# A change to a kernel

A Trainium2 kernel in raw Bass. Each change is traced through the code before it is run; then its result is given, and at the end why.

## The inputs

From the reference program:

~~~python
D_MODEL = 1024
BATCH = 1
SEQ = 512
DEPTH = 1
PLE_DIM = 256
NSA_HEADS = 8
NSA_KV_GROUPS = 2
NSA_REP = NSA_HEADS // NSA_KV_GROUPS
NSA_HEAD_DIM = 64
NSA_WIDTH = NSA_HEADS * NSA_HEAD_DIM
CMP_BLOCK = 32
CMP_STRIDE = 16
SEL_BLOCK = 64
N_SEL = 16
WINDOW = 512
SEL_Q_CHUNK = 16
MLA_HEADS = 8
Q_LORA = 256
KV_LORA = 128
QK_NOPE = 64
QK_ROPE = 32
V_DIM = 64
MLA_WIDTH = MLA_HEADS * V_DIM
ROPE_THETA = 10000.0
MAX_POS_OFFSET = 4096
D_FF = 2816
CONV_WIDTH = 3
Q_BLOCK = 128
EPS = 1e-6
NEG = -1e30
BIG = 1e9
IN_SIZES = (NSA_WIDTH, 6 * NSA_KV_GROUPS * NSA_HEAD_DIM, 3 * NSA_HEADS, Q_LORA, KV_LORA, QK_ROPE, 2 * D_MODEL)
N_IN = NSA_WIDTH + 6 * NSA_KV_GROUPS * NSA_HEAD_DIM + 3 * NSA_HEADS + Q_LORA + KV_LORA + QK_ROPE + 2 * D_MODEL
DEPTH_2 = 2
CHUNK = 64
N_A = DEPTH_2 // 2
N_B = DEPTH_2 - N_A
HGRN_EXPAND = 128
HGRN_HEADS = D_MODEL // 128
HGRN_FDIM = HGRN_HEADS * HGRN_EXPAND
HGRN_VDIM = D_MODEL // HGRN_HEADS
DIFF_HEADS = D_MODEL // 128
REL_BUCKETS = 32
def setup_inputs(seed=0):
    out = dict(first_inputs(seed))
    for name, value in second_inputs(seed + 1).items():
        if name != "x":
            out[name + "_2"] = value
    return out
def setup_inputs(seed=0):
    import zlib
    import numpy as np
    out = dict(_drawn_inputs(seed))
    spreads = {}
    factors = {'nsa_pos_k': 7.295,
     'nsa_ck_b1': 23.104,
     'nsa_cv_b1': 3.869,
     'mla_g_q': 3.298,
     'b_conv': 3.005,
     'b_norm_pre_2': 5.26,
     'b_norm_post_2': 2.934,
     'b_subln_2': 3.035}
    for name, (base, spread) in spreads.items():
        noise = np.random.default_rng([zlib.crc32(name.encode()), seed]).standard_normal(out[name].shape)
        drawn = base * np.exp(spread * noise) if base else spread * noise
        out[name] = jnp.asarray(drawn.astype(out[name].dtype))
    for name, factor in factors.items():
        out[name] = (out[name] * factor).astype(out[name].dtype)
    return out
~~~

## The kernel

This version passes the check below. Parts that the changes do not touch are left out, as marked.

~~~python
import math
from contextlib import ExitStack
import numpy as np
# ... lines 4 to 9 stand in the diff
ACT = mybir.ActivationFunctionType
AX_X = mybir.AxisListType.X
P = 128
T, D = 512, 1024
TT = T // P
KD = D // P
# ... lines 16 to 19 left out
CMP_L, CMP_S = 32, 16
# ... lines 21 to 24 left out
QK = NOPE + ROPE
O_KV = NH * DH
O_TOK = O_KV + 6 * G2 * DH
NTOK = 3 * NH + QL + KVL + ROPE
O_MERGE = O_TOK + NTOK
FF = 2816
NFF = FF // P
PLE = 256
THETA = 10000.0
HH = D // P
FF2 = 4 * D
NFF2 = FF2 // P
LEVELS = (1, 2, 4, 8, 16, 32, 64)
HW2 = T // 2
# ... lines 39 to 44 stand in the diff
TRI = 1280
STOP = None
def rel_segments():
    half = BUCKETS // 2
# ... lines 49 to 65 left out
    slots = []
# ... lines 67 to 102 left out
    for half in range(2):
# ... lines 104 to 132 left out
GROUPS = [("q", 4, "act"), ("kv01", 2, "act"), ("kv24", 2, "act"), ("kv35", 4, "vec"), ("tok", 8, "vec"),
# ... lines 134 to 136 left out
def group_table():
    at, by, out = 0, {"act": 0, "vec": 0, "conv": 0}, {}
    for name, n, reader in GROUPS:
        out[name] = (at, reader, by[reader])
        at += n
# ... lines 142 to 149 stand in the diff
    return u if u < U_DIFF else J_DIFF + (u - U_DIFF) // 2
def program(nc, t, out):
    with ExitStack() as ctx:
        ctx.enter_context(nc.allow_non_contiguous_dma(reason="a few hundred biases and positions, once"))
        def sb(name, shape, dt=F32):
            return ctx.enter_context(nc.sbuf_tensor(name, shape, dt))
        def sem(name):
# ... lines 157 to 167 stand in the diff
        small = sb("small", [P, 256])
        negh = sb("negh", [P, 8])
        lvmask = sb("lvmask", [P, len(LEVELS), HW2], U8)
        idmask = sb("idmask", [P, T], U8)
        def big(a, n):
            return BIG[:, a:a + n]
# ... lines 174 to 182 left out
        tok = big(14624, TT * NTOK).rearrange("p (t c) -> p t c", t=TT)
# ... lines 184 to 194 left out
        uT = BIG[:, :].rearrange("p (f t) -> p f t", t=T)
# ... lines 196 to 199 left out
        hQ, hF, hK = (big(4096 * i, 4096).rearrange("p (h t) -> p h t", h=HH) for i in range(3))
# ... lines 201 to 206 left out
        qp, ks = PB[:, 3584:4096], PB[:, 4096:4608]
        kst = PB[:, 4608:4608 + 384].rearrange("p (c k) -> p c k", c=3)
# ... lines 209 to 215 stand in the diff
        rbt = PB[0:2 * HH, 4480:4480 + BUCKETS]
        lamt = PB[:, 4608:4864].rearrange("p (a d) -> p a d", a=4)
        stage = PB[:, 0:5 * P].rearrange("p (a c) -> p a c", a=5)
# ... lines 219 to 225 stand in the diff
        pmin, psum_, prec = (small[:, a:a + 12].rearrange("p (b q) -> p b q", b=3) for a in (40, 52, 64))
        oss, orr = (small[:, a:a + 8].rearrange("p (b q) -> p b q", b=2) for a in (76, 84))
# ... lines 228 to 239 left out
        C_GAIN = {"mix": 0, "ffn": 8, "hgrn": 16, "mlp0": 24, "kv": 32, "dq": 40, "mlp1": 48}
        C_GQ, C_GKV, C_BCONV = 56, 58, 59
        NROW = 2 * FF // P
        C_CONV = C_BCONV + NROW
        CUT = 3 * NROW // 2
# ... lines 245 to 251 left out
        ring_full = [sem(f"ring_full{i}") for i in range(RING)]
        ring_used = sem("ring_used")
        consts = sem("consts")
        pool_chain, vec_chain, act_chain = sem("pool_chain"), sem("vec_chain"), sem("act_chain")
        cols_psum, cols_ready = sem("cols_psum"), sem("cols_ready")
        ss_ready, rstd_ready, xn_ready = sem("ss_ready"), sem("rstd_ready"), sem("xn_ready")
        tp_full, ht_act, ht_vec = sem("tp_full"), sem("ht_act"), sem("ht_vec")
# ... lines 259 to 264 stand in the diff
        trig_arg, trig_ready, gates_ready = sem("trig_arg"), sem("trig_ready"), sem("gates_ready")
        hid_psum, hid_ready, kvc_psum, kvc_ready = (sem(s) for s in ("hid_psum", "hid_ready", "kvc_psum", "kvc_ready"))
        cs_psum, cs_shift, cs_exp, cs_prob, pc_psum, pc_ready = (sem(s) for s in (
            "cs_psum", "cs_shift", "cs_exp", "cs_prob", "pc_psum", "pc_ready"))
        s_full, p_biased, p_exp, p_scaled = (sem(s) for s in ("s_full", "p_biased", "p_exp", "p_scaled"))
        pt_psum, pt_act, pt_vec, pv_done, o_evac = (sem(s) for s in ("pt_psum", "pt_act", "pt_vec", "pv_done", "o_evac"))
        mq_psum, mq_copied, mk_copied, mtok_done = (sem(s) for s in ("mq_psum", "mq_copied", "mk_copied", "mtok_done"))
        mt_psum, mt_evac = sem("mt_psum"), sem("mt_evac")
        conv_act, conv_vec, gelu_ready, u_ready = (sem(s) for s in ("conv_act", "conv_vec", "gelu_ready", "u_ready"))
        ps_free["conv"] = conv_vec
        pt_in_psum, ple_pt, gate_psum, gate_ready, eg_ready = (sem(s) for s in (
            "pt_in_psum", "ple_pt", "gate_psum", "gate_ready", "eg_ready"))
        relu_ready = sem("relu_ready")
        lv_ready, lv_psum, lv_masked, hs_ready = (sem(s) for s in ("lv_ready", "lv_psum", "lv_masked", "hs_ready"))
        kst_psum, kst_ready, kvs_psum, state_ready = (sem(s) for s in ("kst_psum", "kst_ready", "kvs_psum", "state_ready"))
        ho_psum, ho_ss, ho_r, on_ready, ot_psum, ot_evac = (sem(s) for s in (
            "ho_psum", "ho_ss", "ho_r", "on_ready", "ot_psum", "ot_evac"))
        rel_out, rel_in, hgz = sem("rel_out"), sem("rel_in"), sem("hgz")
        vec_lam, act_lam, merged = sem("vec_lam"), sem("act_lam"), sem("merged")
# ... lines 284 to 293 stand in the diff
            def __call__(self, ins):
# ... lines 295 to 298 left out
        def stop_at(name):
# ... lines 300 to 317 stand in the diff
            elif name == "nsa_ck_w1":
                n_used += 1
# ... lines 320 to 322 left out
            elif name in ("w_uq", "w_ukv"):
                slot_free.append((mq_psum, TT))
            elif name == "ple":
# ... lines 326 to 342 stand in the diff
            sp.wait_ge(stored, 16)
        @block.gpsimd
        def _(pool):
# ... lines 346 to 484 left out
            norm(5)
# ... lines 486 to 491 stand in the diff
            resid(5)
            if stop_at("diff"):
# ... lines 494 to 497 left out
        def _(act):
# ... lines 499 to 508 left out
            for j in range(3):
                for lo, hi in ((j * NROW, min((j + 1) * NROW, CUT)), (max(j * NROW, CUT), (j + 1) * NROW)):
                    if lo >= hi:
                        continue
                    part, r0 = (1, lo) if lo < CUT else (2, lo - CUT)
                    src = t["w_conv"][0][j].rearrange("(r c) -> r c", c=P)[lo - j * NROW:hi - j * NROW, :]
                    act.dma_start(stage[r0:r0 + hi - lo, part, :], src).then_inc(rows_in, 16)
            for j, name in enumerate(("nsa_pos_k", "nsa_pos_v")):
                for g2 in range(G2):
# ... lines 518 to 523 stand in the diff
                kind = NORMS[n]
                if kind != "raw":
                    k = n if n < 2 else n - 1
                    for tt in range(TT):
# ... lines 528 to 533 left out
                        a.activation(XN[:, tt, :], X[:, tt, :], ACT.Square, scale=float(D) ** -0.5,
# ... lines 535 to 554 stand in the diff
                    act.wait_ge(*((eg_ready, 2 * (tt + 1)) if r == 2 else (y_full, 4 * r + tt + 1)))
# ... lines 556 to 593 left out
            def head_out(base, h):
# ... lines 595 to 601 left out
                for tt in range(TT):
                    if i or tt:
                        act.wait_ge(ho_ss, 4 * i + tt)
                    a.activation(junk[:, :], bank[6][:, tt * P:(tt + 1) * P],
                                 ACT.Square, scale=float(P) ** -0.5,
# ... lines 607 to 613 stand in the diff
            for i, dst in enumerate((kcT, vcT)):
                evac("kv01", i, dst).then_inc(ps_free["act"], 1)
            for i, dst in enumerate((ksT, kwT)):
                evac("kv24", i, dst).then_inc(ps_free["act"], 1)
# ... lines 618 to 620 left out
            a.activation(gates[:, :, :], tok[:, :, 0:3 * NH], ACT.Sigmoid).then_inc(gates_ready, 1)
# ... lines 622 to 670 left out
            for j in range(NFF):
                if j >= 2:
                    act.wait_ge(u_ready, j - 1)
                for s in range(2):
                    f = s * NFF + j
                    wait_group("up", 2 * j + s)
# ... lines 677 to 684 stand in the diff
            norm(2)
# ... lines 686 to 691 stand in the diff
                    a.activation(gate[:, tt, h * HALF:(h + 1) * HALF], bank[2 * tt + h][:, :],
                                 ACT.Sigmoid).then_inc(gate_ready, 1)
            resid(2)
            if stop_at("ple"):
                return
# ... lines 697 to 708 stand in the diff
                    act.wait_ge(kvs_psum, h)
# ... lines 710 to 715 stand in the diff
            def mlp(name, l):
                base = NFF2 * l
                for f in range(NFF2):
                    n = base + f
                    if n >= 2:
# ... lines 721 to 734 stand in the diff
            exp(U_DIFF)
            exp(U_DIFF + 1)
            for h in range(HH + 2):
# ... lines 738 to 743 left out
                if 1 <= h <= HH:
# ... lines 745 to 750 stand in the diff
            norm(6)
            mlp("up1", 1)
            resid(6)
        @block.vector
        def _(vec):
            chain = Chain(vec, vec_chain)
            v = nc.vector
            def norm(n):
                kind = NORMS[n]
                if kind != "raw":
                    k = n if n < 2 else n - 1
                    for tt in range(TT):
# ... lines 763 to 781 stand in the diff
                    vec.wait_ge(yr_ready, 4 * r + tt + 1)
                    for h in range(2):
# ... lines 784 to 786 left out
                        src = gate[:, tt, h * HALF:(h + 1) * HALF] if r == 2 else bank[2 * tt + h][:, :]
# ... lines 788 to 838 left out
                v.tensor_copy(vsw[:, tt, :, :].rearrange("p j c -> p (j c)"), b[:, 0:256]).then_inc(ps_free["vec"], 1)
# ... lines 840 to 843 left out
                v.tensor_copy(tok[:, tt, 256 * s:256 * s + n], b[:, 0:n]).then_inc(ps_free["vec"], 1)
# ... lines 845 to 962 left out
                    v.tensor_tensor(mergedT[:, f, :], b[:, :], gm[:, f, :], ALU.mult).then_inc(ps_free["vec"], 1)
                else:
                    tmp = mtmp2[:, f % 2, :]
                    v.tensor_tensor(tmp, b[:, :], gm[:, KD + f, :], ALU.mult).then_inc(ps_free["vec"], 1)
# ... lines 967 to 973 left out
            for j in range(NFF):
                for s in range(2):
# ... lines 976 to 979 left out
                    for tap, sh in ((1, 1), (0, 2)):
                        ins = v.scalar_tensor_tensor(out=y[:, sh:T], in0=b[:, 0:T - sh], scalar=tapcol(tap, f),
                                                     in1=y[:, sh:T], op0=ALU.mult, op1=ALU.add)
                        if tap:
                            chain(ins)
# ... lines 985 to 997 stand in the diff
                    sl = gate[:, tt, h * HALF:(h + 1) * HALF]
                    v.tensor_tensor(sl, bank[2 * tt + h][:, :], sl, ALU.mult).then_inc(eg_ready, 1)
            resid(2)
# ... lines 1001 to 1010 stand in the diff
                i = base + h
                on = on_d if base else on_h
# ... lines 1013 to 1026 left out
            for h in range(HH):
# ... lines 1028 to 1072 left out
                v.tensor_tensor(ks, hK[:, h, :], sfx, ALU.mult).then_inc(hs_ready, 1)
# ... lines 1074 to 1076 left out
                for c in range(1, 3):
                    vec.wait_ge(state_ready, 3 * h + c)
                    v.scalar_tensor_tensor(out=state[:, c, :], in0=state[:, c - 1, :],
# ... lines 1080 to 1085 stand in the diff
            def mlp(name, l):
                for f in range(NFF2):
                    n = NFF2 * l + f
# ... lines 1089 to 1102 stand in the diff
            for m in range(2 * HH):
                chain(v.memset(bias_master(m)[0:DH, T - DH:T], MASKED))
# ... lines 1105 to 1107 left out
            for h in range(HH + 1):
# ... lines 1109 to 1126 left out
                    turned(J_DIFF + h)
                if h + 1 < HH:
# ... lines 1129 to 1134 stand in the diff
            norm(6)
            mlp("up1", 1)
            resid(6)
        @block.tensor
        def _(pe):
# ... lines 1140 to 1147 stand in the diff
                    pe.wait_ge(ps_free[GT[name][1]], GT[name][2] + i - 3)
                elif i == 0:
                    for e in ("act", "vec"):
                        before = sum(c for nm, c, r in GROUPS if r == e and GT[nm][0] < n)
# ... lines 1152 to 1160 stand in the diff
                else:
# ... lines 1162 to 1174 stand in the diff
                        s = slot(name, i // 2)
                        w = s.rearrange("p (k c) -> p k c", k=KD)
                    b = group(name, i)
                    for k in range(KD):
                        lhs = w[:, k, (i % 2) * P:(i % 2 + 1) * P] if weights is None else weights(s, i, k)
                        ins = m.matmul(b[:, :], lhs, x[:, k, :], start=(k == 0), stop=(k == KD - 1))
                    ins.then_inc(ps_full, 1)
            def token_major(name, i, cols, x, si):
                s = slot(name, si)[:, 0:KD * cols].rearrange("p (k c) -> p k c", k=KD)
                for tt in range(TT):
                    b = group(name, i + tt)
                    for k in range(KD):
# ... lines 1187 to 1192 stand in the diff
                    for j in range(2):
                        k = 2 * i + j
                        for tt in range(TT):
                            for h in range(2):
                                ins = m.matmul(bank[2 * tt + h][:, :], x[:, k, tt * P:(tt + 1) * P],
                                               s[:, j * D + h * HALF:j * D + (h + 1) * HALF],
                                               start=(k == 0), stop=(k == nk - 1))
                            if k == nk - 1:
                                ins.then_inc(s_last, 1)
                    if i < nk // 2 - 1:
                        ins.then_inc(ring_used, 1)
# ... lines 1204 to 1369 left out
            for i in range(16):
# ... lines 1371 to 1379 left out
                ins.then_inc(ps_full, 1)
            pe.wait_ge(merged, KD)
            rows_out("w_o", KD, mergedT, y_full)
# ... lines 1383 to 1398 stand in the diff
            pe.wait_ge(p_in, 16)
            for k in range(2):
                for tt in range(TT):
# ... lines 1402 to 1408 stand in the diff
                for h in range(2):
# ... lines 1410 to 1412 left out
                ins.then_inc(y_full, 1)
            if stop_at("ple"):
                return
            def head_turn(base, h):
                pe.wait_ge(on_ready, base + h + 1)
                if base + h:
                    pe.wait_ge(ot_evac, base + h)
                for tt in range(TT):
# ... lines 1421 to 1432 stand in the diff
            for h in range(HH):
# ... lines 1434 to 1463 left out
                for c in range(TT):
# ... lines 1465 to 1467 left out
                    if c:
                        pe.wait_ge(state_ready, 3 * h + c)
                        ins = m.matmul(dst, qp[:, c * P:(c + 1) * P], state[:, c - 1, :], start=False, stop=True)
# ... lines 1471 to 1491 stand in the diff
                h, mm = divmod(i, 2)
# ... lines 1493 to 1496 left out
            for h in range(HH + 2):
# ... lines 1498 to 1512 left out
                    ins.then_inc(pv_done, 1)
# ... lines 1514 to 1520 stand in the diff
def build(nc, names, tensors, out):
# ... lines 1522 to 1528 left out
def kernel(**inputs):
# ... lines 1530 to 1533 left out
    for name in _INS:
        a = np.ascontiguousarray(inputs[name])
        arrays[f"in_{name}_dram"] = a
        args.append(nc.dram_tensor(f"in_{name}_dram", a.shape, mybir.dt.from_np(a.dtype), kind="ExternalInput").ap())
# ... lines 1538 to 1541 left out
~~~

## The check

Each version is built for the chip and then run in the instruction-level simulator with its race detector on. The run must end, and the outputs must be finite and agree with the reference within bounds. A version can fail by a data race, a semaphore race, a deadlock, NaN or inf, wrong values, a read of memory that it has not written, or a refusal by the build. The simulator fills memory that was never written with NaN and refuses most reads of bytes that still belong to an earlier tile.

## Change 1, to the kernel above

~~~diff
--- before.py
+++ after.py
@@ -4,6 +4,7 @@
 import concourse.bass as bass
 from concourse import mybir
 F32 = mybir.dt.float32
+F32R = mybir.dt.float32r
 I32 = mybir.dt.int32
 U8 = mybir.dt.uint8
 ALU = mybir.AluOpType
@@ -39,6 +40,7 @@
 BUCKETS, MAXDIST = 32, 128
 LAM_INIT = 0.8 - 0.6 * math.exp(-0.3 * 1)
 RING, SLOT = 5, 2048
+RAW, HL = 2, 3
 HALF = D // 2
 QOFF = {3: 0, 2: 512, 0: 896, 1: 1024}
 QORDER = (3, 2, 0, 1)
@@ -142,8 +144,11 @@
         by[reader] += n
     return out
 GT = group_table()
+NEXT = (None, "up", "ple_gate", "hq", "up0", "dk", "up1")
 NORMS = ("mix", "ffn", "raw", "hgrn", "mlp0", "kvq", "mlp1")
+ROWS = {"w_o": KD, "down": NFF, "ple_gate": KD, "h_out": KD, "down0": NFF2, "d_out": KD, "down1": NFF2}
 UNITS_NSA, UNITS_MLA, UNITS_DIFF = 2 * NH, MH, 2 * HH
+TOKEN_MAJOR = ("hi", "hg", "dv")
 J_MLA, J_DIFF = UNITS_NSA, UNITS_NSA + UNITS_MLA
 U_DIFF = J_DIFF
 def job_of(u):
@@ -157,11 +162,21 @@
             return ctx.enter_context(nc.semaphore(name))
         bank = [ctx.enter_context(nc.psum_tensor(f"bank{i}", [P, 512], F32)) for i in range(8)]
         X = sb("X", [P, TT, D])
-        HT = sb("HT", [P, KD, T])
-        ring = sb("ring", [P, RING, SLOT])
         BIG = sb("BIG", [P, 8 * 2048])
-        GM = sb("GM", [P, 8192])
-        PB = sb("PB", [P, 5 * TRI])
+        with ExitStack() as first:
+            def sb1(name, shape):
+                return first.enter_context(nc.sbuf_tensor(name, shape, F32))
+            HT = sb1("HT", [P, KD, T])
+            GM = sb1("GM", [P, 8192])
+            PB = sb1("PB", [P, 5 * TRI])
+            ring = sb1("ring", [P, RING, SLOT])
+        HXh = sb("HXh", [P, KD, T], F32R)
+        HX2h = sb("HX2h", [P, KD, T], F32R)
+        HXl = sb("HXl", [P, KD, T], F32R)
+        HX2l = sb("HX2l", [P, KD, T], F32R)
+        sb("pb_rest", [P, 5 * TRI - KD * T])
+        raw = sb("raw", [P, RAW, SLOT])
+        WHL = sb("WHL", [P, HL, 2, D], F32R)
         GB = sb("GB", [P, D])
         ident = sb("ident", [P, P])
         cols = sb("cols", [P, 300])
@@ -209,7 +224,6 @@
         state = PB[:, 4992:4992 + 384].rearrange("p (c k) -> p c k", c=3)
         dK, dQ = (big(4096 * i, 4096).rearrange("p (h t) -> p h t", h=HH) for i in range(2))
         dV = big(8192, 4096).rearrange("p (t d) -> p t d", t=TT)
-        HT2 = GM[:, 0:4096].rearrange("p (k t) -> p k t", k=KD)
         on_h, on_d = (x.rearrange("p (b t c) -> p b t c", b=2, t=TT) for x in (PB[:, 5376:6400], GM[:, 0:1024]))
         subg = sb("subg", [P, 2, P])
         vec16 = PB[0:2 * HH, 3 * TRI:3 * TRI + 640]
@@ -219,7 +233,7 @@
         junk = sb("junk", [P, P])
         rel_dram = nc.dram_tensor("rel_dram", [2 * HH, P, 641], F32)
         def bias_master(m):
-            return GM[:, 4096 + 512 * m:4608 + 512 * m] if m < 8 else big(12288 + 512 * (m - 8), 512)
+            return GM[:, 512 * m:512 * (m + 1)] if m >= 8 else big(12288 + 512 * m, 512)
         ss, rstd = small[:, 0:4], small[:, 4:8]
         yss, yms, yr = small[:, 8:16], small[:, 16:20], small[:, 20:24]
         mss, mr = small[:, 24:32], small[:, 32:40]
@@ -259,6 +273,8 @@
         y_full, yss_ready, yr_ready = sem("y_full"), sem("yss_ready"), sem("yr_ready")
         t_full, x_ready, gain_in = sem("t_full"), sem("x_ready"), sem("gain_in")
         ps_full = sem("ps_full")
+        w_hi, w_lo, x_hi, x_lo = sem("w_hi"), sem("w_lo"), sem("x_hi"), sem("x_lo")
+        dq_hi, dq_lo = sem("dq_hi"), sem("dq_lo")
         ps_free = {"act": sem("ps_free_act"), "vec": sem("ps_free_vec")}
         mss_ready, mr_ready, mtok_ready = sem("mss_ready"), sem("mr_ready"), sem("mtok_ready")
         mct_psum, mct_ready = sem("mct_psum"), sem("mct_ready")
@@ -284,10 +300,23 @@
         stored = sem("stored")
         slots = weight_slots(t)
         slot_at = {(name, i): n for n, (name, i, _) in enumerate(slots)}
-        full_after, added = [], [0] * RING
+        n0 = slot_at["up", 0]
+        def place(n):
+            return n % RING if n < n0 else (n - n0) % RAW
+        full_after, added, before, held = [], [0] * RING, [], {}
         for n, (_, _, parts) in enumerate(slots):
-            added[n % RING] += 16 * len(parts)
-            full_after.append(added[n % RING])
+            added[place(n)] += 16 * len(parts)
+            full_after.append(added[place(n)])
+            before.append(held.get(place(n)))
+            held[place(n)] = n
+            if n == n0 - 1:
+                under = [held[RAW + i] for i in range(HL)]
+        units, unit_at = [], {}
+        for n, (name, i, _) in enumerate(slots):
+            if n >= n0 and name != "ple":
+                for j in range(2):
+                    unit_at[name, 2 * i + j] = len(units)
+                    units.append((n, j))
         class Chain:
             def __init__(self, eng, s):
                 self.eng, self.s, self.n = eng, s, 0
@@ -300,18 +329,30 @@
             return STOP == name
         def ycount(r, tt):
             return 8 * r + 2 * tt - (tt if r == 2 else 4 if r > 2 else 0)
-        slot_free, n_used = [], 0
+        slot_free, unit_free, n_used = [], [], 0
         outs = {"w_o": (y_full, 4), "down": (y_full, 8), "ple_gate": (gate_psum, 4), "h_out": (y_full, 16),
                 "down0": (y_full, 20), "d_out": (y_full, 24), "down1": (y_full, 28)}
         for n, (name, i, _) in enumerate(slots):
             g0 = GT[name][0] if name in GT else None
-            if name in outs:
+            if n >= n0 and name != "ple":
+                for j in range(2):
+                    if name in outs and 2 * i + j == ROWS[name] - 1:
+                        unit_free.append(outs[name])
+                    elif name in outs or name in TOKEN_MAJOR and j == 0:
+                        n_used += 1
+                        unit_free.append((ring_used, n_used))
+                    elif name in TOKEN_MAJOR:
+                        unit_free.append((ps_full, g0 + 4 * (i + 1)))
+                    else:
+                        unit_free.append((ps_full, g0 + 2 * i + j + 1))
+                slot_free.append((w_lo, len(unit_free)))
+            elif name in outs:
                 if n + 1 < len(slots) and slots[n + 1][0] == name:
                     n_used += 1
                     slot_free.append((ring_used, n_used))
                 else:
                     slot_free.append(outs[name])
-            elif name in ("kv35", "tok", "hi", "hg", "dv"):
+            elif name in ("kv35", "tok"):
                 slot_free.append((ps_full, g0 + 4 * (i + 1)))
             elif name in ("br_nsa", "br_mla"):
                 slot_free.append((ps_full, GT["br"][0] + 8 * i + (8 if name == "br_mla" else 4)))
@@ -326,17 +367,32 @@
                 slot_free.append((y_full, 12))
             else:
                 slot_free.append((ps_full, g0 + 2 * (i + 1)))
+        last = len(slots)
+        last = last if STOP is None else slot_at[{"mix": "up", "ffn": "ple_gate", "ple": "hq", "hgrn": "up0", "diff": "up1"}[STOP], 0]
+        n_units = sum(1 for n, _ in units if n < last)
+        def raw_unit(w):
+            n, j = units[w]
+            s = raw[:, place(n), :]
+            if slots[n][0] in ROWS or slots[n][0] in TOKEN_MAJOR:
+                return s[:, j * D:(j + 1) * D], lambda part: WHL[:, w % HL, part, :]
+            return s.rearrange("p (k a c) -> p k a c", k=KD, a=2)[:, :, j, :], \
+                lambda part: WHL[:, w % HL, part, :].rearrange("p (k c) -> p k c", k=KD)
+        def ht0(n):
+            return 8 * n - 4
+        x0, nx = {}, 0
+        for name in ("down", "h_out", "down0", "d_out", "down1"):
+            x0[name] = nx
+            nx += ROWS[name]
         block = ctx.enter_context(nc.Block())
         @block.sync
         def _(sp):
             sp.dma_start(X[:, :, :], t["x"][0].rearrange("(t p) d -> p t d", p=P)).then_inc(x_in, 16)
-            last = len(slots) if STOP is None else slot_at[{"mix": "up", "ffn": "ple_gate", "ple": "hq", "hgrn": "up0", "diff": "up1"}[STOP], 0]
             for n, (name, i, parts) in enumerate(slots[:last]):
-                if n >= RING:
-                    sp.wait_ge(*slot_free[n - RING])
-                s = ring[:, n % RING, :]
+                if before[n] is not None:
+                    sp.wait_ge(*slot_free[before[n]])
+                s = ring[:, place(n), :] if n < n0 else raw[:, place(n), :]
                 for view, src in parts:
-                    sp.dma_start(view(s), src).then_inc(ring_full[n % RING], 16)
+                    sp.dma_start(view(s), src).then_inc(ring_full[place(n)], 16)
             nres = 7 if STOP is None else {"mix": 1, "ffn": 2, "ple": 3, "hgrn": 4, "diff": 6}[STOP]
             sp.wait_ge(x_ready, 4 * nres)
             sp.dma_start(out[0].rearrange("(t p) d -> p t d", p=P), X[:, :, :]).then_inc(stored, 16)
@@ -486,6 +542,8 @@
             pool.wait_ge(rel_out, 16)
             pool.wait_ge(tp_full, 8 * 6)
             for m in range(2 * HH):
+                if m == HH:
+                    pool.wait_ge(ps_full, GT["dv"][0] + 16)
                 src = bass.AP(rel_dram, m * P * 641 + P - 1, [[640, P], [1, T]])
                 pool.dma_start(bias_master(m), src).then_inc(rel_in, 16)
             head_stats(HH, HH)
@@ -518,6 +576,31 @@
                     act.dma_start(stage[0:CMP_L, 3 + j, g2 * DH:(g2 + 1) * DH], t[name][0]).then_inc(rows_in, 16)
             def copy(dst, src, **k):
                 return a.activation(dst, src, ACT.Copy, **k)
+            done = [0]
+            def split(w):
+                while done[0] <= min(w, n_units - 1):
+                    u = done[0]
+                    act.wait_ge(ring_full[place(units[u][0])], full_after[units[u][0]])
+                    act.wait_ge(*(unit_free[u - HL] if u >= HL else slot_free[under[u]]))
+                    src, dst = raw_unit(u)
+                    copy(dst(0), src).then_inc(w_hi, 1)
+                    done[0] += 1
+            def rows_split(name, x, ready):
+                nk, w = ROWS[name], unit_at[name, 0]
+                def high(k):
+                    act.wait_ge(*ready(k))
+                    if k >= KD:
+                        act.wait_ge(*unit_free[w + k - KD])
+                    copy(HXh[:, k % KD, :], x[:, k, :]).then_inc(x_hi, 1)
+                for k in range(4):
+                    high(k)
+                    if k == 1:
+                        split(w + 2)
+                for k in range(nk):
+                    if k + 4 < nk:
+                        high(k + 4)
+                    if k < nk - 1:
+                        split(w + k + HL)
             def wait_group(name, i):
                 act.wait_ge(ps_full, GT[name][0] + i + 1)
             def norm(n):
@@ -535,20 +618,24 @@
                                      accum_out=ss[:, tt:tt + 1]).then_inc(ss_ready, 1)
                 if n == 0:
                     act.wait_ge(cols_ready, 1)
-                for kt in range(0, KD, 2):
+                    for kt in range(0, KD, 2):
+                        act.wait_ge(tp_full, kt + 1)
+                        c = C_GAIN[kind] + kt
+                        copy(HT[:, kt, :], bank[4 + kt % 4][:, :], scale=cols[:, c:c + 1]).then_inc(ht_act, 1)
+                    return
+                split(unit_at[NEXT[n], 0] + 1)
+                for kt in range(KD):
                     act.wait_ge(tp_full, 8 * n + kt + 1)
                     src = bank[4 + kt % 4][:, :]
                     if kind == "raw":
-                        copy(HT[:, kt, :], src).then_inc(ht_act, 1)
-                    elif kind == "kvq":
-                        copy(HT[:, kt, :], src, scale=cols[:, C_GAIN["kv"] + kt:C_GAIN["kv"] + kt + 1]) \
-                            .then_inc(act_chain, 1)
-                        chain.n += 1
-                        copy(HT2[:, kt, :], src, scale=cols[:, C_GAIN["dq"] + kt:C_GAIN["dq"] + kt + 1]) \
-                            .then_inc(ht_act, 1)
-                    else:
-                        c = C_GAIN[kind] + kt
-                        copy(HT[:, kt, :], src, scale=cols[:, c:c + 1]).then_inc(ht_act, 1)
+                        copy(HXh[:, kt, :], src).then_inc(ht_act, 1)
+                        continue
+                    c = C_GAIN["kv" if kind == "kvq" else kind] + kt
+                    copy(HXh[:, kt, :], src, scale=cols[:, c:c + 1]).then_inc(ht_act, 1)
+                    if kind == "kvq":
+                        c = C_GAIN["dq"] + kt
+                        copy(HX2h[:, kt, :], src, scale=cols[:, c:c + 1]).then_inc(dq_hi, 1)
+                split(unit_at[NEXT[n], 0] + 2)
             def resid(r):
                 for tt in range(TT):
                     n = ycount(r, tt)
@@ -607,7 +694,7 @@
                                  accum_out=oss[:, i % 2, tt:tt + 1]).then_inc(ho_ss, 1)
             def head_evac(base, h):
                 act.wait_ge(ot_psum, base + h + 1)
-                copy(HT[:, h, :], bank[7][:, :]).then_inc(ot_evac, 1)
+                copy((dQ if base else hQ)[:, h, :], bank[7][:, :]).then_inc(ot_evac, 1)
             norm(0)
             for r in range(R4):
                 evac("q", r, qT[:, r, :], scale=-(DH ** -0.5)).then_inc(ps_free["act"], 1)
@@ -677,8 +764,11 @@
                     a.activation(cv[:, j % 2, s, :], bank[(GT["up"][0] + 2 * j + s) % 4][:, :], ACT.Identity,
                                  bias=cols[:, C_BCONV + f:C_BCONV + f + 1],
                                  scale=tapcol(2, f)).then_inc(conv_act, 1)
+                    if f < 2 * NFF - 1:
+                        split(unit_at["up", 2 * j + s] + HL)
                 act.wait_ge(conv_vec, 2 * j + 1)
                 a.activation(cv[:, j % 2, 2, :], cv[:, j % 2, 0, :], ACT.Gelu_apprx_tanh).then_inc(gelu_ready, 1)
+            rows_split("down", uT, lambda k: (u_ready, k + 1))
             resid(1)
             if stop_at("ffn"):
                 return
@@ -686,6 +776,8 @@
             for k in range(2):
                 act.wait_ge(pt_in_psum, k + 1)
                 copy(pT[:, k, :], bank[k][:, :]).then_inc(ple_pt, 1)
+            for k in range(KD - 1):
+                split(unit_at["ple_gate", k] + HL)
             for tt in range(TT):
                 act.wait_ge(gate_psum, tt + 1)
                 for h in range(2):
@@ -697,12 +789,20 @@
             norm(3)
             for h in range(HH):
                 evac("hq", h, hQ[:, h, :], ACT.Silu).then_inc(ps_free["act"], 1)
+                split(unit_at["hq", h] + HL)
             for h in range(HH):
                 chain(evac("hf", h, hF[:, h, :], ACT.Sigmoid))
                 evac("hf", h, hK[:, h, :], ACT.Sigmoid, scale=-1.0).then_inc(ps_free["act"], 1)
+                split(unit_at["hf", h] + HL)
+            for i in range(8):
+                split(unit_at["hi", i] + HL)
             for i in range(16):
                 s, tt = divmod(i, TT)
+                if tt == 0:
+                    split(unit_at["hg", 2 * s] + HL)
                 evac("hg", i, hG[:, tt, 256 * s:256 * (s + 1)], ACT.Silu).then_inc(ps_free["act"], 1)
+                if tt == TT - 1:
+                    split(unit_at["hg", 2 * s + 1] + HL)
             for h in range(HH):
                 act.wait_ge(kst_psum, h + 1)
                 if h:
@@ -710,6 +810,7 @@
                 copy(kst[:, :, :].rearrange("p c k -> p (c k)"), bank[4][:, 0:384]).then_inc(kst_ready, 1)
                 head_out(0, h)
                 head_evac(0, h)
+            rows_split("h_out", hQ, lambda k: (ot_evac, k + 1))
             resid(3)
             if stop_at("hgrn"):
                 return
@@ -721,14 +822,21 @@
                         act.wait_ge(u_ready, NFF + n - 1)
                     evac(name, f, PB[:, 3072 + 512 * (n % 2):3584 + 512 * (n % 2)], ACT.Relu) \
                         .then_inc(ps_free["act"], 1)
+                    if f < NFF2 - 1:
+                        split(unit_at[name, f] + HL)
+                rows_split(f"down{l}", uT, lambda k: (u_ready, NFF + NFF2 * l + k + 1))
             norm(4)
             mlp("up0", 0)
             resid(4)
             norm(5)
             for h in range(HH):
                 evac("dk", h, dK[:, h, :]).then_inc(ps_free["act"], 1)
+                split(unit_at["dk", h] + HL)
+            for i in range(8):
+                split(unit_at["dv", i] + HL)
             for h in range(HH):
                 evac("dq", h, dQ[:, h, :], scale=-(DH ** -0.5)).then_inc(ps_free["act"], 1)
+                split(unit_at["dq", h] + HL)
             act.wait_ge(lam_in, 32)
             act.wait_ge(vec_lam, 1)
             a.activation(lam[:, 2:4], lam[:, 0:2], ACT.Exp).then_inc(act_lam, 1)
@@ -745,6 +853,7 @@
                     head_out(HH, h - 1)
                 if h >= 2:
                     head_evac(HH, h - 2)
+            rows_split("d_out", dQ, lambda k: (ot_evac, HH + k + 1))
             resid(5)
             if stop_at("diff"):
                 return
@@ -763,19 +872,55 @@
                         vec.wait_ge(rstd_ready, 4 * k + tt + 1)
                         v.tensor_scalar(XN[:, tt, :], X[:, tt, :], rstd[:, tt:tt + 1], None,
                                         ALU.mult).then_inc(xn_ready, 1)
-                for kt in range(1, KD, 2):
-                    vec.wait_ge(tp_full, 8 * n + kt + 1)
+                if n == 0:
+                    for kt in range(1, KD, 2):
+                        vec.wait_ge(tp_full, kt + 1)
+                        c = C_GAIN[kind] + kt
+                        v.tensor_scalar(HT[:, kt, :], bank[4 + kt % 4][:, :], cols[:, c:c + 1], None,
+                                        ALU.mult).then_inc(ht_vec, 1)
+                    return
+                split(unit_at[NEXT[n], 0] + 1)
+                for kt in range(KD):
+                    vec.wait_ge(ht_act, ht0(n) + kt + 1)
+                    if kind == "kvq":
+                        vec.wait_ge(dq_hi, kt + 1)
                     src = bank[4 + kt % 4][:, :]
+                    high = HXh[:, kt, :].bitcast(F32)
                     if kind == "raw":
-                        v.tensor_copy(HT[:, kt, :], src).then_inc(ht_vec, 1)
-                    elif kind == "kvq":
-                        c = C_GAIN["kv"] + kt
-                        chain(v.tensor_scalar(HT[:, kt, :], src, cols[:, c:c + 1], None, ALU.mult))
+                        v.tensor_tensor(HXl[:, kt, :], src, high, ALU.subtract).then_inc(ht_vec, 1)
+                        continue
+                    c = C_GAIN["kv" if kind == "kvq" else kind] + kt
+                    v.scalar_tensor_tensor(out=HXl[:, kt, :], in0=src, scalar=cols[:, c:c + 1], in1=high,
+                                           op0=ALU.mult, op1=ALU.subtract).then_inc(ht_vec, 1)
+                    if kind == "kvq":
                         c = C_GAIN["dq"] + kt
-                        v.tensor_scalar(HT2[:, kt, :], src, cols[:, c:c + 1], None, ALU.mult).then_inc(ht_vec, 1)
-                    else:
-                        c = C_GAIN[kind] + kt
-                        v.tensor_scalar(HT[:, kt, :], src, cols[:, c:c + 1], None, ALU.mult).then_inc(ht_vec, 1)
+                        v.scalar_tensor_tensor(out=HX2l[:, kt, :], in0=src, scalar=cols[:, c:c + 1],
+                                               in1=HX2h[:, kt, :].bitcast(F32), op0=ALU.mult,
+                                               op1=ALU.subtract).then_inc(dq_lo, 1)
+                split(unit_at[NEXT[n], 0] + 2)
+            done = [0]
+            def split(w):
+                while done[0] <= min(w, n_units - 1):
+                    u = done[0]
+                    vec.wait_ge(w_hi, u + 1)
+                    src, dst = raw_unit(u)
+                    v.tensor_tensor(dst(1), src, dst(0).bitcast(F32), ALU.subtract).then_inc(w_lo, 1)
+                    done[0] += 1
+            def rows_split(name, x):
+                nk, w = ROWS[name], unit_at[name, 0]
+                def low(k):
+                    vec.wait_ge(x_hi, x0[name] + k + 1)
+                    v.tensor_tensor(HXl[:, k % KD, :], x[:, k, :], HXh[:, k % KD, :].bitcast(F32),
+                                    ALU.subtract).then_inc(x_lo, 1)
+                for k in range(4):
+                    low(k)
+                    if k == 1:
+                        split(w + 2)
+                for k in range(nk):
+                    if k + 4 < nk:
+                        low(k + 4)
+                    if k < nk - 1:
+                        split(w + k + HL)
             def resid(r):
                 vec.wait_ge(gain_in, 16 * (r + 1))
                 for tt in range(TT):
@@ -985,13 +1130,18 @@
                             chain.settle()
                         else:
                             ins.then_inc(conv_vec, 1)
+                    if f < 2 * NFF - 1:
+                        split(unit_at["up", 2 * j + s] + HL)
                 vec.wait_ge(conv_vec, 2 * j + 2)
                 vec.wait_ge(gelu_ready, j + 1)
                 v.tensor_tensor(uT[:, j, :], cv[:, j % 2, 2, :], cv[:, j % 2, 1, :], ALU.mult).then_inc(u_ready, 1)
+            rows_split("down", uT)
             resid(1)
             if stop_at("ffn"):
                 return
             norm(2)
+            for k in range(KD - 1):
+                split(unit_at["ple_gate", k] + HL)
             for tt in range(TT):
                 vec.wait_ge(y_full, 8 + tt + 1)
                 for h in range(2):
@@ -1001,10 +1151,19 @@
             if stop_at("ple"):
                 return
             norm(3)
+            for name in ("hq", "hf"):
+                for h in range(HH):
+                    split(unit_at[name, h] + HL)
             for i in range(16):
                 s, tt = divmod(i, TT)
+                if tt == 0:
+                    split(unit_at["hi", 2 * s] + HL)
                 b = wait_group("hi", i)
                 v.tensor_copy(hI[:, tt, 256 * s:256 * (s + 1)], b[:, 0:256]).then_inc(ps_free["vec"], 1)
+                if tt == TT - 1:
+                    split(unit_at["hi", 2 * s + 1] + HL)
+            for i in range(8):
+                split(unit_at["hg", i] + HL)
             vec.wait_ge(hgz, 1)
             chain(v.memset(klv[:, :, :], 0.0))
             def gated(base, h, gain, g):
@@ -1080,6 +1239,7 @@
                                            scalar=pfx[:, c * P + P - 1:c * P + P], in1=bank[5][:, c * P:(c + 1) * P],
                                            op0=ALU.mult, op1=ALU.add).then_inc(state_ready, 1)
                 gated(0, h, subg[:, 0, :], hG[:, :, h * P:(h + 1) * P])
+            rows_split("h_out", hQ)
             resid(3)
             if stop_at("hgrn"):
                 return
@@ -1089,14 +1249,25 @@
                     vec.wait_ge(ps_free["act"], GT[name][2] + f + 1)
                     r = PB[:, 3072 + 512 * (n % 2):3584 + 512 * (n % 2)]
                     v.tensor_tensor(uT[:, f, :], r, r, ALU.mult).then_inc(u_ready, 1)
+                    if f < NFF2 - 1:
+                        split(unit_at[name, f] + HL)
+                rows_split(f"down{l}", uT)
             norm(4)
             mlp("up0", 0)
             resid(4)
             norm(5)
+            for h in range(HH):
+                split(unit_at["dk", h] + HL)
             for i in range(16):
                 s, tt = divmod(i, TT)
+                if tt == 0:
+                    split(unit_at["dv", 2 * s] + HL)
                 b = wait_group("dv", i)
                 v.tensor_copy(dV[:, tt, 256 * s:256 * (s + 1)], b[:, 0:256]).then_inc(ps_free["vec"], 1)
+                if tt == TT - 1:
+                    split(unit_at["dv", 2 * s + 1] + HL)
+            for h in range(HH):
+                split(unit_at["dq", h] + HL)
             vec.wait_ge(act_lam, 1)
             chain(v.tensor_scalar(lam[:, 4:5], lam[:, 3:4], lam[:, 2:3], -LAM_INIT, ALU.subtract, ALU.add))
             vec.wait_ge(rel_in, 16 * 2 * HH)
@@ -1129,6 +1300,7 @@
                     biased(u + 3, bias_master(2 * h + 3))
                 if h:
                     gated(HH, h - 1, subg[:, 1, :], None)
+            rows_split("d_out", dQ)
             resid(5)
             if stop_at("diff"):
                 return
@@ -1140,8 +1312,12 @@
             m = nc.tensor
             def slot(name, i=0):
                 n = slot_at[name, i]
-                pe.wait_ge(ring_full[n % RING], full_after[n])
-                return ring[:, n % RING, :]
+                pe.wait_ge(ring_full[place(n)], full_after[n])
+                return ring[:, place(n), :] if n < n0 else raw[:, place(n), :]
+            def unit(name, i):
+                w = unit_at[name, i]
+                pe.wait_ge(w_lo, w + 1)
+                return WHL[:, w % HL, 0, :], WHL[:, w % HL, 1, :]
             def group(name, i):
                 n = GT[name][0] + i
                 if i >= 4:
@@ -1152,9 +1328,11 @@
                         if before:
                             pe.wait_ge(ps_free[e], before)
                 return bank[n % 4]
-            def ht_ready(n):
-                pe.wait_ge(ht_act, 4 * (n + 1))
-                pe.wait_ge(ht_vec, 4 * (n + 1))
+            def x_wait(n, k):
+                if n == 5.5:
+                    pe.wait_ge(dq_lo, k + 1)
+                elif n is not None:
+                    pe.wait_ge(ht_vec, ht0(n) + k + 1)
             def norm(n):
                 if NORMS[n] == "raw":
                     pe.wait_ge(x_ready, 4 * n)
@@ -1162,13 +1340,17 @@
                     pe.wait_ge(xn_ready, 4 * ((n if n < 2 else n - 1) + 1))
                 src = X if NORMS[n] == "raw" else XN
                 for kt in range(KD):
-                    if kt >= 4:
-                        pe.wait_ge((ht_act, ht_vec)[kt % 2], 4 * n + (kt - 4) // 2 + 1)
+                    if kt >= 4 and n == 0:
+                        pe.wait_ge((ht_act, ht_vec)[kt % 2], (kt - 4) // 2 + 1)
+                    elif kt >= 4:
+                        x_wait(5.5 if n == 5 else n, kt - 4)
                     for tt in range(TT):
                         ins = m.transpose(bank[4 + kt % 4][:, tt * P:(tt + 1) * P], src[:, tt, kt * P:(kt + 1) * P],
                                           ident[:, :])
                     ins.then_inc(tp_full, 1)
-                ht_ready(n)
+                if n == 0:
+                    pe.wait_ge(ht_act, 4)
+                    pe.wait_ge(ht_vec, 4)
             def feature_major(name, n, x, weights=None):
                 for i in range(n):
                     if i % 2 == 0:
@@ -1187,6 +1369,51 @@
                         ins = m.matmul(b[:, 0:cols], x[:, k, tt * P:(tt + 1) * P], s[:, k, :], start=(k == 0),
                                        stop=(k == KD - 1))
                     ins.then_inc(ps_full, 1)
+            def split_features(name, n, norm=None, x=(HXh, HXl)):
+                for i in range(n):
+                    wh, wl = (w.rearrange("p (k c) -> p k c", k=KD) for w in unit(name, i))
+                    b = group(name, i)
+                    for k in range(KD):
+                        if i == 0:
+                            x_wait(norm, k)
+                        m.matmul(b[:, :], wh[:, k, :], x[0][:, k, :], start=(k == 0), stop=False)
+                        m.matmul(b[:, :], wh[:, k, :], x[1][:, k, :], start=False, stop=False)
+                        ins = m.matmul(b[:, :], wl[:, k, :], x[0][:, k, :], start=False, stop=(k == KD - 1))
+                    ins.then_inc(ps_full, 1)
+            def split_tokens(name):
+                for s in range(D // 256):
+                    for half in range(2):
+                        wh, wl = (w.rearrange("p (k c) -> p k c", k=KD // 2) for w in unit(name, 2 * s + half))
+                        for tt in range(TT):
+                            b = group(name, 4 * s + tt) if half == 0 else bank[(GT[name][0] + 4 * s + tt) % 4]
+                            for k in range(KD // 2):
+                                xh, xl = (x[:, half * KD // 2 + k, tt * P:(tt + 1) * P] for x in (HXh, HXl))
+                                first, end = half + k == 0, half == 1 and k == KD // 2 - 1
+                                m.matmul(b[:, 0:256], xh, wh[:, k, :], start=first, stop=False)
+                                m.matmul(b[:, 0:256], xh, wl[:, k, :], start=False, stop=False)
+                                ins = m.matmul(b[:, 0:256], xl, wh[:, k, :], start=False, stop=end)
+                            if half == 1:
+                                ins.then_inc(ps_full, 1)
+                            elif tt == TT - 1:
+                                ins.then_inc(ring_used, 1)
+            def split_rows(name, s_last, norm=None):
+                nk = ROWS[name]
+                for k in range(nk):
+                    wh, wl = unit(name, k)
+                    if norm is None:
+                        pe.wait_ge(x_lo, x0[name] + k + 1)
+                    elif k == 0:
+                        x_wait(norm, KD - 1)
+                    for tt in range(TT):
+                        xh, xl = (x[:, k % KD, tt * P:(tt + 1) * P] for x in (HXh, HXl))
+                        for i, (x, w) in enumerate(((xh, wh), (xh, wl), (xl, wh))):
+                            for h in range(2):
+                                ins = m.matmul(bank[2 * tt + h][:, :], x, w[:, h * HALF:(h + 1) * HALF],
+                                               start=(k == 0 and i == 0), stop=(k == nk - 1 and i == 2))
+                        if k == nk - 1:
+                            ins.then_inc(s_last, 1)
+                    if k < nk - 1:
+                        ins.then_inc(ring_used, 1)
             def rows_out(name, nk, x, s_last):
                 for i in range(nk // 2):
                     s = slot(name, i)
@@ -1383,16 +1610,10 @@
             if stop_at("mix"):
                 return
             norm(1)
-            for j in range(NFF):
-                w = slot("up", j).rearrange("p (k a c) -> p k a c", k=KD, a=2)
-                for i in (2 * j, 2 * j + 1):
-                    b = group("up", i)
-                    for k in range(KD):
-                        ins = m.matmul(b[:, :], w[:, k, i % 2, :], HT[:, k, :], start=(k == 0), stop=(k == KD - 1))
-                    ins.then_inc(ps_full, 1)
+            split_features("up", 2 * NFF, 1)
             pe.wait_ge(conv_vec, 2 * NFF)
             pe.wait_ge(u_ready, NFF)
-            rows_out("down", NFF, uT, y_full)
+            split_rows("down", y_full)
             if stop_at("ffn"):
                 return
             norm(2)
@@ -1402,7 +1623,7 @@
                     ins = m.transpose(bank[k][:, tt * P:(tt + 1) * P], ptok[:, tt, k * P:(k + 1) * P], ident[:, :])
                 ins.then_inc(pt_in_psum, 1)
             pe.wait_ge(ple_pt, 2)
-            rows_out("ple_gate", KD, HT, gate_psum)
+            split_rows("ple_gate", gate_psum, 2)
             s = slot("ple")
             for tt in range(TT):
                 pe.wait_ge(gate_ready, 2 * (tt + 1))
@@ -1421,12 +1642,10 @@
                     ins = m.transpose(bank[7][:, tt * P:(tt + 1) * P], (on_d if base else on_h)[:, h % 2, tt, :], ident[:, :])
                 ins.then_inc(ot_psum, 1)
             norm(3)
-            feature_major("hq", 8, HT)
-            feature_major("hf", 8, HT)
-            for i in range(4):
-                token_major("hi", 4 * i, 256, HT, i)
-            for i in range(4):
-                token_major("hg", 4 * i, 256, HT, i)
+            split_features("hq", 8, 3)
+            split_features("hf", 8)
+            split_tokens("hi")
+            split_tokens("hg")
             pe.wait_ge(ps_free["act"], GT["hg"][2] + 16)
             pe.wait_ge(ps_free["vec"], GT["hi"][2] + 16)
             NL = len(LEVELS)
@@ -1471,21 +1690,20 @@
                 ins.then_inc(ho_psum, 1)
                 head_turn(0, h)
             pe.wait_ge(ot_evac, HH)
-            rows_out("h_out", KD, HT, y_full)
+            split_rows("h_out", y_full)
             if stop_at("hgrn"):
                 return
             def mlp(l):
                 norm(4 + 2 * l)
-                feature_major(f"up{l}", NFF2, HT)
+                split_features(f"up{l}", NFF2, 4 + 2 * l)
                 pe.wait_ge(ps_free["act"], GT[f"up{l}"][2] + NFF2)
                 pe.wait_ge(u_ready, NFF + NFF2 * (l + 1))
-                rows_out(f"down{l}", NFF2, uT, y_full)
+                split_rows(f"down{l}", y_full)
             mlp(0)
             norm(5)
-            feature_major("dk", 8, HT)
-            for i in range(4):
-                token_major("dv", 4 * i, 256, HT, i)
-            feature_major("dq", 8, HT2)
+            split_features("dk", 8, 5)
+            split_tokens("dv")
+            split_features("dq", 8, 5.5, (HX2h, HX2l))
             pe.wait_ge(ps_free["act"], GT["dq"][2] + 8)
             pe.wait_ge(ps_free["vec"], GT["dv"][2] + 16)
             def diff_scores(i):
@@ -1514,7 +1732,7 @@
                 if h >= 2:
                     head_turn(HH, h - 2)
             pe.wait_ge(ot_evac, 2 * HH)
-            rows_out("d_out", KD, HT, y_full)
+            split_rows("d_out", y_full)
             if stop_at("diff"):
                 return
             mlp(1)
~~~

### Trace

1. Hunks in order.
 - Constants: F32R, `RAW, HL = 2, 3`, NEXT, ROWS, TOKEN_MAJOR.
 - Allocation: HT, GM, PB and ring are freed; HXh, HX2h, HXl, HX2l, pb_rest, raw and WHL are laid over them.
 - HT2 goes; bias_master halves swap between BIG and GM.
 - New semaphores w_hi, w_lo, x_hi, x_lo, dq_hi, dq_lo; `place`, `before`, `under`, `units`, `unit_free`.
 - SP: DMAs to raw slots after n0. Pool: a wait before bias master 8.
 - ScalarE: high parts, `split`, `rows_split`, and head_evac into hQ/dQ. VectorE: low parts.
 - TensorE: split_features, split_tokens, split_rows; ht_ready replaced by x_wait.

2. Space. Freed: 16384 + 32768 + 25600 + 40960 = 115712 bytes per partition. New: 4 × 16384 + 2304 × 4 + 2 × 8192 + 3 × 2 × 4096 = 65536 + 9216 + 16384 + 24576 = 115712. No growth. The overlay is HXh = HT, HX2h = GM[0:4096], HXl = GM[4096:8192], HX2l = PB[0:4096], pb_rest = PB[4096:6400], raw = ring 0 and 1, WHL = ring 2 to 4.

3. Can WHL be written while ring slots 2 to 4 are in use? At n = n0-1, `under = [held[RAW + i] ...]` names the last occupants of slots 2, 3, 4. For u < 3, ScalarE waits `slot_free[under[u]]`, a TensorE completion. Raw slots wait on `before[n]`, which for n0 and n0+1 are the occupants of ring 0 and 1. Both handovers are closed.

4. Unit recycling. Unit u writes WHL[u%3] after `unit_free[u - HL]`. For up, unit 0 is freed at ps_full g0+1, unit 43 at g0+44. In the conv loop, step (j, s) calls split up to unit 2j+s+3, which needs group 2j+s, already evacuated by ScalarE. The last call, f = 42 (unit 41 or so, order by j), prefetches into down; f = 43 is skipped. `rows_split` takes unit w+2 after k=1, needing up unit 43, done. VectorE waits `w_hi` u+1, and raw is released on w_lo, the later reader. No cycle appears.

5. Rows: does `high(k)` overwrite a live HX slice? For k = 8 it waits unit_free[w], TensorE finished row 0; at k = 21, row 13. `low(k)` follows x_hi at x0+k+1; x0 is 0 for down, 22 for h_out, 30 for down0, 62 for d_out, 70 for down1, and TensorE waits x_lo with the same offsets. ring_used counts match: nk-1 per rows matrix, one per token slot's first half.

6. Norm counters. Norm 0 gives 4 on ht_act and ht_vec; each later norm gives 8, so `ht0(n) = 8n-4` holds: 4 for n=1, 36 for n=5. Banks 4 to 7 are rewritten at kt ≥ 4 after the VectorE read of kt-4; for n=5 after dq_lo, whose producer also waited dq_hi, so ScalarE's second read is finished. Removing ht_ready leaves banks 4 to 7 covered by the k = 0..7 x_waits of the next matmul.

7. split_tokens keeps four partial sums, one per bank 0 to 3, between halves. `start` is true only at half 0, k 0, so no second clearing of has_written in an open bank occurs. The Trainium skill's PSUM page says a first_mm clears the whole bank, which is harmless here since only one group lives in each.

8. bias_master m ≥ 8 sits in GM[4096:8192] = HXl. Pool waits `ps_full` at dv's 16th group, after dk and dv read HXl; dq reads HX2h and HX2l. on_d = GM[0:1024] lies in HX2h, written only after dq. The d_out low parts wait for x_hi, which ScalarE raises after its p_biased wait for VectorE's last biased read. Closed.

9. What else lives in PB[0:4096], now HX2l? `vec16 = PB[0:2*HH, 3*TRI:3*TRI+640]` is columns 3840 to 4479 on partitions 0 to 15. HX2l[:, 7, :] is PB[3584:4096] on all partitions. Columns 3840 to 4095 are shared. rbt at 4480 and lamt at 4608 lie in pb_rest, clear.

10. When is vec16 live? It is the 640-wide source laid out for rel_dram rows of 641; the DMA that stores it raises rel_out, and two of Pool's later lines are `norm(5)`, `pool.wait_ge(rel_out, 16)`. The issuing line is left out. Its date can be bounded: qp and ks (3584 to 4607) and the up0 Relu buffer PB[3584:4096] share the same columns, so in the passing code a transfer that is awaited only after norm(5) has to start after the up0 writes, during down0 or Pool's resid(4).

11. Does anything hold VectorE's norm(5) write until that transfer has read vec16? VectorE waits rstd_ready, ht_act and dq_hi, then
`v.scalar_tensor_tensor(out=HX2l[:, kt, :], ...)` at kt = 7. ht_act comes from ScalarE after tp_full; rstd_ready comes from Pool's norm(5), which precedes Pool's rel_out wait. VectorE's `rel_in` wait comes only after dk, dv and the dq splits. Program order on Pool orders the issue of the DMA, not its completion: the Trainium skill's DMA page says only the completion semaphore tells that data has landed. In the old code norm(5) wrote HT and GM, never PB.

12. The transfer is not small: 16 × 128 rows of about 640 floats, roughly 5 MB, so it can well be in flight through norm(5). Even if it ended early, no printed edge orders its read before the HX2l write.

13. Other overlay users (cv, hG, gate) have left-out addresses, so no finding rests on them. F32R operands are produced as F32R by ScalarE or VectorE, and reads for subtraction are bitcast to F32.

14. Forecast: the split arithmetic, counters and unit ring hold. The fault to expect is norm(5)'s HX2l slice 7 written over vec16 while the DMA to rel_dram may still read it, an unordered access to SBUF that the race detector would report. The remaining doubt is a left-out earlier wait on rel_out, which would make the printed one redundant.

Verdict before the run: it fails with a data race (chance of passing: 32 in 100).

### Result

The version passed the check.

## Why change 1 passed

A near version failed with a data race:

~~~text
PsumBankConflict: PSUM bank conflict (core 0): DVE READ(bank4) and the earlier Activation READ(bank4) both use PSUM bank 4, partitions 0-31, and nothing orders them: the earlier instruction is Activation instruction #772 and engine DVE is only synchronized with Activation instructions through #771.
Prior Instruction I-3082 : ACT Activation out=[dt.float32r@HX2h_set:[[4096, 128], [1, 512]]] in=[dt.float32@bank4_set:[[512, 128], [1, 512]], 0, dt.float32@cols_set+40:[[300, 128], [1, 1]], 0] func=ActivationFunctionType.Copy  update:S[dq_hi]++1
[cut]
~~~

From that version to this one:

~~~diff
--- before.py
+++ after.py
@@ -883,4 +883,6 @@
                 for kt in range(KD):
                     vec.wait_ge(ht_act, ht0(n) + kt + 1)
+                    if kind == "kvq":
+                        vec.wait_ge(dq_hi, kt + 1)
                     src = bank[4 + kt % 4][:, :]
                     high = HXh[:, kt, :].bitcast(F32)
@@ -892,5 +894,4 @@
                                            op0=ALU.mult, op1=ALU.subtract).then_inc(ht_vec, 1)
                     if kind == "kvq":
-                        vec.wait_ge(dq_hi, kt + 1)
                         c = C_GAIN["dq"] + kt
                         v.scalar_tensor_tensor(out=HX2l[:, kt, :], in0=src, scalar=cols[:, c:c + 1],
~~~

The riskiest new place is `norm(5)`. Before, banks were divided by parity: ScalarE took even `kt`, VectorE odd, and each made both the `kv` and `dq` copies of its own bank. Now both engines read every bank `4 + kt % 4`. ScalarE reads it twice, raising `ht_act` after the `HXh` copy and `dq_hi` after the `HX2h` copy; VectorE then reads it for `HXl` and `HX2l`.

`vec.wait_ge(ht_act, ht0(n) + kt + 1)` covers only ScalarE's first read. The line that keeps it right is `vec.wait_ge(dq_hi, kt + 1)` above VectorE's first read, so both ScalarE reads have finished. At `kt` = 0 the values are 37 and 1.

In the near version that wait stood after the `HXl` instruction. The message names the consequence: a DVE read of bank 4 against Activation #772, which writes `HX2h` and updates `dq_hi`, with DVE synchronized only through #771, likely the `HXh` copy. Neither read needs the other's result, but the two may not overlap on the bank. The rule is in the message and in the Trainium skill's PSUM page: two engines on one bank and quadrant collide, reads against reads included. The other norms after `norm(0)` need only `ht_act`, because ScalarE reads each bank once there.

On a chip. No chip run of this version is shown, and a pass in the simulator leaves that open.

The trace in hindsight. Steps 10 and 11 went wrong. From "awaited only after norm(5)" step 10 inferred that the transfer "has to start after the up0 writes". The place of `pool.wait_ge(rel_out, 16)` fixes neither the start of the transfer nor every edge from it; the issuing line, which step 11 takes to be Pool's, and what guards `vec16` are not printed. The overlap of columns 3840 to 4095 with `HX2l` is real, but the pass shows no unordered access there, so the passing version does not have the forecast race. The printed code supported an open question, not a forecast of a data race.

Step 6 cited `dq_hi` only for TensorE's rewriting of the banks. It never asked whether VectorE's first read meets ScalarE's second; the order of `ht_act`, `dq_hi` and `src` in the vector `norm` shows that directly. Its last sentence does not hold for `norm(5)`: the `ht_vec` waits of `dk`, the next matmul, do not cover VectorE's second read of bank 7, at `kt` = 7; the `dq_lo` waits at the start of `dq` do, and `dk` and `dv` use only banks 0 to 3.

Step 4 also misnamed the last conv call: it is j = 21, s = 0, f = 21, which asks for unit 45. Its conclusion stands.

To carry over. When a change makes two engines read the same PSUM bank, check that the second engine waits for the first engine's last read of that bank, not just for the instruction whose result it needs.
